# Ordering of the first token-list product on the Pool-written token numbers, with simplified bias-picker and gate-transpose hand-offs between Pool, DVE, PE and SP

A Trainium2 kernel in raw Bass, reviewed for correctness before it was run.

## The reference

~~~python
import math
import jax, jax.numpy as jnp
from jax import lax
import numpy as np
D_MODEL = 1024
BATCH = 1
SEQ = 512
DEPTH = 1
N_DIFF_HEADS = 4
DIFF_QK_DIM = 64
DIFF_V_DIM = 2 * DIFF_QK_DIM
DIFF_WIDTH = N_DIFF_HEADS * DIFF_V_DIM
N_RET_HEADS = 4
RET_QK_DIM = 64
RET_V_DIM = 2 * RET_QK_DIM
RET_WIDTH = N_RET_HEADS * RET_V_DIM
MIX_WIDTH = DIFF_WIDTH + RET_WIDTH
PROJ_SIZES = (
    N_DIFF_HEADS * 2 * DIFF_QK_DIM,
    N_DIFF_HEADS * 2 * DIFF_QK_DIM,
    DIFF_WIDTH,
    N_RET_HEADS * RET_QK_DIM,
    N_RET_HEADS * RET_QK_DIM,
    RET_WIDTH,
    RET_WIDTH,
)
PROJ_WIDTH = sum(PROJ_SIZES)
PROJ_SPLITS = tuple(int(s) for s in np.cumsum(PROJ_SIZES)[:-1])
ROPE_THETA = 10000.0
Q_BLOCK = 128
RET_CHUNK = 128
RMS_EPS = 1e-5
N_EXPERTS = 32
TOP_K = 4
D_FF_EXPERT = D_MODEL
SWIGLU_LIMIT = 7.0
SWIGLU_ALPHA = 1.702
MOE_BLOCK = 128
kernel_name = 'hybrid_diffattn_retention_moe'
def rms_norm(x, g):
    xf = x.astype(jnp.float32)
    y = xf * lax.rsqrt(jnp.mean(xf * xf, axis=-1, keepdims=True) + RMS_EPS)
    return (y * g.astype(jnp.float32)).astype(x.dtype)
def rope(x, positions):
    d = x.shape[-1]
    inv_freq = 1.0 / (ROPE_THETA ** (jnp.arange(0, d, 2, dtype=jnp.float32) / d))
    ang = positions.astype(jnp.float32)[..., None] * inv_freq
    ang = ang.reshape(ang.shape[:2] + (1,) * (x.ndim - 3) + (d // 2,))
    cos = jnp.concatenate([jnp.cos(ang), jnp.cos(ang)], axis=-1)
    sin = jnp.concatenate([jnp.sin(ang), jnp.sin(ang)], axis=-1)
    xf = x.astype(jnp.float32)
    x1, x2 = xf[..., : d // 2], xf[..., d // 2:]
    rot = jnp.concatenate([-x2, x1], axis=-1)
    return (xf * cos + rot * sin).astype(x.dtype)
def diff_attention(q, k, v, lam):
    B, S, H, _ = v.shape
    n_blocks = S // Q_BLOCK
    scale = DIFF_QK_DIM ** -0.5
    k_pos = jnp.arange(S)
    def block(i):
        start = i * Q_BLOCK
        qb = lax.dynamic_slice_in_dim(q, start, Q_BLOCK, axis=1)
        s = jnp.einsum('bqhmd,bkhmd->bhmqk', qb, k,
                       preferred_element_type=jnp.float32) * scale
        q_pos = start + jnp.arange(Q_BLOCK)
        causal = k_pos[None, :] <= q_pos[:, None]
        s = jnp.where(causal, s, -jnp.inf)
        p = jax.nn.softmax(s, axis=-1)
        a = p[:, :, 0] - lam * p[:, :, 1]
        return jnp.einsum('bhqk,bkhd->bqhd', a.astype(v.dtype), v)
    out = lax.map(block, jnp.arange(n_blocks))
    return jnp.moveaxis(out, 0, 1).reshape(B, S, H, v.shape[-1])
def retention(q, k, v, log_decay):
    B, S, H, dk = q.shape
    dv = v.shape[-1]
    C = RET_CHUNK
    nc = S // C
    q = q.reshape(B, nc, C, H, dk)
    k = (k * (dk ** -0.5)).reshape(B, nc, C, H, dk)
    v = v.reshape(B, nc, C, H, dv)
    idx = jnp.arange(C, dtype=jnp.float32)
    rel = idx[:, None] - idx[None, :]
    intra_decay = jnp.where(rel >= 0,
                            jnp.exp(log_decay[:, None, None] * jnp.maximum(rel, 0.0)),
                            0.0)
    scores = jnp.einsum('bnihd,bnjhd->bnhij', q, k,
                        preferred_element_type=jnp.float32) * intra_decay
    y_intra = jnp.einsum('bnhij,bnjhe->bnihe', scores, v.astype(jnp.float32))
    k_decay = jnp.exp(log_decay[None, :] * (C - 1 - idx)[:, None])
    kv = jnp.einsum('bnjhd,jh,bnjhe->bnhde', k.astype(jnp.float32), k_decay,
                    v.astype(jnp.float32))
    chunk_decay = jnp.exp(log_decay * C)[None, :, None, None]
    def step(state, kv_c):
        return chunk_decay * state + kv_c, state
    init = jnp.zeros((B, H, dk, dv), jnp.float32)
    _, prev = lax.scan(step, init, jnp.moveaxis(kv, 1, 0))
    prev = jnp.moveaxis(prev, 0, 1)
    q_decay = jnp.exp(log_decay[None, :] * (idx + 1.0)[:, None])
    y_cross = jnp.einsum('bnihd,ih,bnhde->bnihe', q.astype(jnp.float32), q_decay, prev)
    return (y_intra + y_cross).reshape(B, S, H, dv).astype(v.dtype)
def moe(x2d, w_router, b_router, w_in, b_in, w_out, b_out):
    N, D = x2d.shape
    logits = (x2d @ w_router).astype(jnp.float32) + b_router.astype(jnp.float32)
    top_val, top_idx = lax.top_k(logits, TOP_K)
    gates = jax.nn.softmax(top_val, axis=-1)
    NK = N * TOP_K
    e_flat = top_idx.reshape(NK)
    tok = jnp.arange(NK) // TOP_K
    order = jnp.argsort(e_flat)
    e_s = e_flat[order]
    tok_s = tok[order]
    g_s = gates.reshape(NK)[order]
    counts = jnp.bincount(e_flat, length=N_EXPERTS)
    offsets = jnp.cumsum(counts) - counts
    padded = ((counts + MOE_BLOCK - 1) // MOE_BLOCK) * MOE_BLOCK
    pad_end = jnp.cumsum(padded)
    pad_off = pad_end - padded
    dest = pad_off[e_s] + (jnp.arange(NK) - offsets[e_s])
    P = ((NK + MOE_BLOCK - 1) // MOE_BLOCK) * MOE_BLOCK + N_EXPERTS * MOE_BLOCK
    n_blk = P // MOE_BLOCK
    x_buf = jnp.zeros((P, D), x2d.dtype).at[dest].set(x2d[tok_s])
    blk_expert = jnp.minimum(
        jnp.searchsorted(pad_end, jnp.arange(n_blk) * MOE_BLOCK, side='right'),
        N_EXPERTS - 1)
    def expert_block(args):
        xb, e = args
        h = xb @ w_in[e] + b_in[e]
        glu = jnp.minimum(h[:, ::2], SWIGLU_LIMIT)
        lin = jnp.clip(h[:, 1::2], -SWIGLU_LIMIT, SWIGLU_LIMIT)
        act = glu * jax.nn.sigmoid(SWIGLU_ALPHA * glu) * (lin + 1.0)
        return act @ w_out[e] + b_out[e]
    y_buf = lax.map(expert_block,
                    (x_buf.reshape(n_blk, MOE_BLOCK, D), blk_expert)).reshape(P, D)
    y = y_buf[dest] * g_s[:, None].astype(y_buf.dtype)
    return jax.ops.segment_sum(y, tok_s, num_segments=N)
def setup_inputs(seed: int = 0) -> dict:
    key = jax.random.key(seed)
    ks = jax.random.split(key, 20)
    f32 = jnp.float32
    L = DEPTH
    x = jax.random.normal(ks[0], (BATCH, SEQ, D_MODEL), f32)
    positions = jnp.broadcast_to(jnp.arange(SEQ, dtype=jnp.int32), (BATCH, SEQ))
    norm1_g = 1.0 + 0.02 * jax.random.normal(ks[1], (L, D_MODEL), f32)
    w_in = jax.random.normal(ks[2], (L, D_MODEL, PROJ_WIDTH), f32) * D_MODEL ** -0.5
    lambda_q1 = 0.1 * jax.random.normal(ks[3], (L, DIFF_QK_DIM), f32)
    lambda_k1 = 0.1 * jax.random.normal(ks[4], (L, DIFF_QK_DIM), f32)
    lambda_q2 = 0.1 * jax.random.normal(ks[5], (L, DIFF_QK_DIM), f32)
    lambda_k2 = 0.1 * jax.random.normal(ks[6], (L, DIFF_QK_DIM), f32)
    diff_norm_g = 1.0 + 0.02 * jax.random.normal(ks[7], (L, DIFF_V_DIM), f32)
    ret_norm_g = 1.0 + 0.02 * jax.random.normal(ks[8], (L, N_RET_HEADS, RET_V_DIM), f32)
    w_o = jax.random.normal(ks[9], (L, MIX_WIDTH, D_MODEL), f32) * MIX_WIDTH ** -0.5
    norm2_g = 1.0 + 0.02 * jax.random.normal(ks[10], (L, D_MODEL), f32)
    w_router = jax.random.normal(ks[11], (L, D_MODEL, N_EXPERTS), f32) * D_MODEL ** -0.5
    b_router = 0.01 * jax.random.normal(ks[12], (L, N_EXPERTS), f32)
    w_moe_in = jax.random.normal(ks[13], (L, N_EXPERTS, D_MODEL, 2 * D_FF_EXPERT), f32) * D_MODEL ** -0.5
    b_moe_in = 0.01 * jax.random.normal(ks[14], (L, N_EXPERTS, 2 * D_FF_EXPERT), f32)
    w_moe_out = jax.random.normal(ks[15], (L, N_EXPERTS, D_FF_EXPERT, D_MODEL), f32) * D_FF_EXPERT ** -0.5
    b_moe_out = 0.01 * jax.random.normal(ks[16], (L, N_EXPERTS, D_MODEL), f32)
    norm_f_g = 1.0 + 0.02 * jax.random.normal(ks[17], (D_MODEL,), f32)
    return {'x': x, 'positions': positions, 'norm1_g': norm1_g, 'w_in': w_in,
            'lambda_q1': lambda_q1, 'lambda_k1': lambda_k1,
            'lambda_q2': lambda_q2, 'lambda_k2': lambda_k2,
            'diff_norm_g': diff_norm_g, 'ret_norm_g': ret_norm_g, 'w_o': w_o,
            'norm2_g': norm2_g, 'w_router': w_router, 'b_router': b_router,
            'w_moe_in': w_moe_in, 'b_moe_in': b_moe_in,
            'w_moe_out': w_moe_out, 'b_moe_out': b_moe_out, 'norm_f_g': norm_f_g}
def reference(x, positions, norm1_g, w_in, lambda_q1, lambda_k1, lambda_q2, lambda_k2,
              diff_norm_g, ret_norm_g, w_o, norm2_g, w_router, b_router,
              w_moe_in, b_moe_in, w_moe_out, b_moe_out, norm_f_g):
    B, S, D = x.shape
    log_decay = jnp.log(1.0 - 2.0 ** (-5.0 - jnp.arange(N_RET_HEADS, dtype=jnp.float32)))
    for l in range(DEPTH):
        h = rms_norm(x, norm1_g[l])
        proj = h @ w_in[l]
        dq, dk, dv, rq, rk, rv, rg = jnp.split(proj, PROJ_SPLITS, axis=-1)
        dq = rope(dq.reshape(B, S, N_DIFF_HEADS, 2, DIFF_QK_DIM), positions)
        dk = rope(dk.reshape(B, S, N_DIFF_HEADS, 2, DIFF_QK_DIM), positions)
        dv = dv.reshape(B, S, N_DIFF_HEADS, DIFF_V_DIM)
        lam_init = 0.8 - 0.6 * math.exp(-0.3 * l)
        lam = (jnp.exp(jnp.sum(lambda_q1[l].astype(jnp.float32) * lambda_k1[l].astype(jnp.float32)))
               - jnp.exp(jnp.sum(lambda_q2[l].astype(jnp.float32) * lambda_k2[l].astype(jnp.float32)))
               + lam_init)
        d_out = diff_attention(dq, dk, dv, lam)
        d_out = rms_norm(d_out, diff_norm_g[l]) * (1.0 - lam_init)
        rq = rope(rq.reshape(B, S, N_RET_HEADS, RET_QK_DIM), positions)
        rk = rope(rk.reshape(B, S, N_RET_HEADS, RET_QK_DIM), positions)
        rv = rv.reshape(B, S, N_RET_HEADS, RET_V_DIM)
        r_out = rms_norm(retention(rq, rk, rv, log_decay), ret_norm_g[l])
        r_out = r_out.reshape(B, S, RET_WIDTH) * jax.nn.silu(rg)
        mix = jnp.concatenate([d_out.reshape(B, S, DIFF_WIDTH), r_out], axis=-1)
        x = x + mix @ w_o[l]
        h2 = rms_norm(x, norm2_g[l]).reshape(B * S, D)
        y = moe(h2, w_router[l], b_router[l], w_moe_in[l], b_moe_in[l],
                w_moe_out[l], b_moe_out[l])
        x = x + y.reshape(B, S, D)
    return rms_norm(x, norm_f_g)
_drawn_inputs = setup_inputs
def setup_inputs(seed=0):
    import zlib
    import numpy as np
    out = dict(_drawn_inputs(seed))
    spreads = {}
    factors = {'lambda_q2': 8.0, 'b_moe_in': 8.0, 'b_moe_out': 8.0, 'norm_f_g': 2.881}
    for name, (base, spread) in spreads.items():
        noise = np.random.default_rng([zlib.crc32(name.encode()), seed]).standard_normal(out[name].shape)
        drawn = base * np.exp(spread * noise) if base else spread * noise
        out[name] = __import__('jax').numpy.asarray(drawn.astype(out[name].dtype))
    for name, factor in factors.items():
        out[name] = (out[name] * factor).astype(out[name].dtype)
    return out
~~~

## The kernel before

This version failed with a data race:

~~~text
RaceCondition: Single-core race (core 0)
READ(work) without proper synchronization with prior op WRITE(work) which is Pool instruction #44, but this READ is only synchronized with Pool instructions through #43.
Prior Instruction I-4764 :  PL TensorCopy wait:S[tokens_named]>=12 out=[dt.bfloat16@work_set+8992:[[43008, 128], [1, 8]]] in=[dt.float32@work_set+4488:[[21504, 128], [1, 8]]]  update:S[tokens_named]++1
Current Instruction I-2520 :  PE Matmult wait:S[first_list_step]>=1 out=[dt.float32@pair3_set+64:[[1024, 128], [1, 2]]] in=[dt.bfloat16@work_set+8992:[[43008, 128], [1, 2]], dt.bfloat16@work_set+20480:[[43008, 128], [1, 128]]] start_tensor_calc=True stop_tensor_calc=False tile_size=(128, 128) tile_position=(0, 0) 
~~~

Parts that the change does not touch are left out, as marked.

~~~python
from contextlib import ExitStack
import math
import numpy as np
import concourse.bass as bass
from concourse import mybir
F32 = mybir.dt.float32
F32R = mybir.dt.float32r
BF16 = mybir.dt.bfloat16
I32 = mybir.dt.int32
U32 = mybir.dt.uint32
ALU = mybir.AluOpType
ACT = mybir.ActivationFunctionType
AX_X = mybir.AxisListType.X
P = 128
SEQ = 512
D = 1024
NT = SEQ // P
KT = D // P
PROJ = 3072
EPS = 1e-5
CW = 256
NCHUNK = PROJ // CW
CQ, CK, CV, CRQ, CRK, CRV, CRG = 0, 512, 1024, 1536, 1792, 2048, 2560
NH = 4
DQ = 64
SCALE = DQ ** -0.5
LAM_INIT = 0.8 - 0.6 * math.exp(-0.3 * 0)
NE = 32
TOPK = 4
FF = 1024
LIMIT = 7.0
SWI_ALPHA = 1.702
RING = 12
W_RAW = 5
OUT_CHUNKS = KT // 2
WO_FROM = NCHUNK - W_RAW
N_SMALL = 5
KH = KT // 2
HALF = 1024
QUARTERS = KT // 2
CHUNKS = 12
DOWN, SECOND = 4, 8
RAW = 6
PARTS = 3
SLOTS = P
MAX_PASSES = SEQ * TOPK // SLOTS + NE - 1
IN_BLOCK = 8
BLOCKS = (MAX_PASSES - 1 + IN_BLOCK - 1) // IN_BLOCK
IN_TABLE = BLOCKS * IN_BLOCK + 3
STEPS_PER_PASS = 2
ACT_LIMIT = LIMIT / (1.0 + math.exp(-SWI_ALPHA * LIMIT))
NOWHERE = 2 * TOPK * SEQ
LIST_ROWS = NE * SEQ
ROPE_CHUNKS = (0, 1, 2, 3, 6, 7)
TWO_PI_A = 6.28125
TWO_PI_B = round((2 * math.pi - TWO_PI_A) * 2.0 ** 20) / 2.0 ** 20
TWO_PI_C = 2 * math.pi - TWO_PI_A - TWO_PI_B
PI_F = 3.1415925
MAGIC = 12582912.0
MASKED = -1.0e30
C_IDENT, C_DECAY, C_QDEC, C_KDEC, C_FREQ = 0, 128, 640, 896, 900
C_N = 932
# ... lines 63 to 80 left out
def build(nc, x, positions, norm1_g, w_in, lambda_q1, lambda_k1, lambda_q2, lambda_k2, diff_norm_g,
# ... lines 82 to 84 left out
    with ctx:
        def sb(name, shape, dt=F32):
            return ctx.enter_context(nc.sbuf_tensor(name, shape, dt))
        def sem(name):
            return ctx.enter_context(nc.semaphore(name))
        def sems(name, n):
            return [sem(f"{name}{i}") for i in range(n)]
        def wait(eng, semaphore, value):
            if not (isinstance(value, int) and value <= 0):
                eng.wait_ge(semaphore, value)
# ... lines 95 to 98 left out
        h2_dram = nc.dram_tensor("h2_rows", [SEQ, D], F32, kind="Internal").ap()
        lists_dram = nc.dram_tensor("slot_lists", [LIST_ROWS, 4], I32, kind="Internal").ap()
        y_dram = nc.dram_tensor("expert_rows", [SEQ * TOPK, D], F32, kind="Internal").ap()
        with nc.sbuf_tensor("ring_split", [P, RAW, 2 * HALF], F32R) as ring_split:
            pass
        ring = sb("ring", [P, RAW, KT, CW])
        with nc.sbuf_tensor("late_ring", [P, RING - RAW, KT, CW], F32) as late_ring:
# ... lines 106 to 108 left out
        with nc.sbuf_tensor("operands", [P, 20480], F32R) as operands:
# ... lines 110 to 136 left out
        def slot(n):
            return ring[:, n] if n < RAW else late_ring[:, n - RAW]
        def w(a, n, rows=P):
            return work[0:rows, a:a + n]
        proj = w(0, NT * PROJ).rearrange("p (i c) -> p i c", i=NT)
# ... lines 142 to 174 left out
        gate_parts = w(20672, NT * 3 * NE).rearrange("p (i a e) -> p i a e", i=NT, a=3)
        slot_number = w(4096, SLOTS)
        within = w(4224, NT * NE).rearrange("p (i e) -> p i e", i=NT)
        of_first = w(4352, NT * NE).rearrange("p (i e) -> p i e", i=NT)
# ... lines 179 to 183 left out
        counts_upto = w(4544, NE)
        first_slots = w(10240, NT * SLOTS // 2).bitcast(BF16).rearrange("p (i t) -> p i t", i=NT)
        entries = w(18944, NT * TOPK * 4).bitcast(I32).rearrange("p (i r c) -> p i r c", i=NT, r=TOPK)
        entry_at = w(19008, NT * TOPK).bitcast(I32).rearrange("p (i r) -> p i r", i=NT)
# ... lines 188 to 203 left out
        top8 = w(20128, 8)
        top8_f = w(20136, 8)
        top8_i = w(20144, 8).bitcast(U32)
        picked = w(20160, NT * NE).rearrange("p (i e) -> p i e", i=NT)
        expo = w(20288, NE)
        gates = w(20320, NT * NE).rearrange("p (i e) -> p i e", i=NT)
        rank = w(20448, NE)
        picked_bf = w(20480, NT * NE // 2).bitcast(BF16).rearrange("p (i e) -> p i e", i=NT)
        ones_row = w(20544, NE)
        expert_id = w(20608, NE)
        rstat = w(20640, 16)
        pass_number = w(21120, 1)
        expert_rows = w(21128, NE)
        junk_out = w(8192, D)
        def halves(a):
            return operands[:, a:a + KT * SLOTS].rearrange("p (k t) -> p k t", k=KT)
        xT_hi, xT_lo, actT_hi, actT_lo = (halves(n * KT * SLOTS) for n in range(4))
        sig = w(7680, HALF // 2)
        lin = w(8192, HALF // 2)
        act_rows = w(8704, HALF).rearrange("p (b c) -> p b c", b=2)
        y_rows = w(9728, D)
        b_in_parts = operands[:, 17920:17920 + FF]
        gf_row = w(12288, D)
        x_rows = w(13312, D)
        pick_bias = operands[:, 6144:6144 + 2 * SLOTS].rearrange("p (f t) -> p f t", f=2)
        raw = [ring[:, s].rearrange("p k c -> p (k c)").rearrange("p (k c) -> p k c", c=HALF) for s in range(RAW)]
        hi, lo = ([split[:, s].rearrange("p (k c) -> p k c", c=HALF) for s in range(a, a + PARTS)]
# ... lines 231 to 235 left out
        wo_hi = [rows_of(m) for m in (ring_split[:, (NCHUNK - 1) % W_RAW], ring_split[:, W_RAW], split[:, 0], split[:, PARTS])]
        parts = [(ring[:, s:s + 2] if s < RAW else late_ring[:, s - RAW:s - RAW + 2])
                 .rearrange("p a k c -> p (a k c)")
                 .rearrange("p (i c) -> p i c", i=NT) for s in (0, 2, 4, 6)]
        pair = [ctx.enter_context(nc.psum_tensor(f"pair{i}", [P, 2, 512], F32)) for i in range(4)]
# ... lines 241 to 375 left out
        class Chain:
# ... lines 377 to 381 left out
            def settle(self):
                wait(self.eng, self.sem, self.before + self.n)
        def for_all_partitions(row):
            return row.partition_broadcast(P)
# ... lines 386 to 425 left out
        def _(sp):
# ... lines 427 to 437 left out
            for q in range(OUT_CHUNKS):
                sp.wait_ge(w_hi_made, WO_FROM + q + 1)
                sp.wait_ge(w_lo_made, WO_FROM + q + 1)
                sp.dma_start(wo_raw[q], w_o_rows[q]).then_inc(wo_full[q], 16)
            def load(p, j, src):
                c = Step(p, j)
                sp.wait_ge(hi_made, c.number + (1 - RAW))
                sp.wait_ge(lo_made, c.number + (1 - RAW))
                sp.dma_start(raw[c.slot], src).then_inc(raw_full[c.slot], 16)
            def expert_of(p):
                return sp.value_load(at(pass_expert, p), min_val=0, max_val=NE - 1)
# ... lines 449 to 451 left out
                    load(p, k, up_chunk(e, 0, k))
                for k in range(QUARTERS):
                    load(p, DOWN + k, down_chunk(before, k))
                for k in range(QUARTERS):
                    load(p, SECOND + k, up_chunk(e, 1, k))
            def first_chunk(e, n):
                return up_chunk(e, n // QUARTERS, n % QUARTERS)
            for i in range(NT - 1):
                sp.wait_ge(h2_ready, i + 1)
                sp.dma_start(h2_dram[i * P:(i + 1) * P, :], h2_row[:, i, :]).then_inc(h2_stored, 16)
            sp.wait_ge(wo_done, NT)
            sp.wait_ge(b_out_split, 1)
            sp.wait_ge(b_in_split, 4)
            for n in range(RAW):
                sp.dma_start(raw[n], first_chunk(0, n)).then_inc(early_loaded, 16)
            load_pass_count(sp)
            first = expert_of(0)
            sp.wait_ge(early_loaded, 16 * RAW)
            with sp.If(first < 1):
                for n in range(RAW):
                    sp.sem_inc(raw_full[n], 16)
            with sp.Else():
                for n in range(RAW):
                    sp.dma_start(raw[n], first_chunk(first, n)).then_inc(raw_full[n], 16)
            sp.wait_ge(pool_passed, 1)
# ... lines 477 to 486 left out
            for r in range(TOPK):
                if r < TOPK - 1:
# ... lines 489 to 491 left out
                    sp.sem_inc(sp_passed, 1)
                else:
                    sp.wait_ge(chunk_used, all_used)
                sp.wait_ge(scattered, rows_out[r])
                rows = y_dram.rearrange("(i p r) c -> r p i c", p=P, r=TOPK)[r]
                if r < TOPK - 1:
                    sp.dma_start(parts[r], rows).then_inc(parts_loaded[r], 16)
                else:
                    for i in range(NT):
                        sp.dma_start(parts[r][:, i, :], rows[:, i, :]).then_inc(rows_loaded[i], 16)
            for i in range(NT):
                sp.wait_ge(out_ready, i + 1)
# ... lines 504 to 508 left out
        def _(pe):
# ... lines 510 to 542 left out
            for c in range(1, NCHUNK):
                pe.wait_ge(w_hi_made, c + 1)
                for i in range(NT):
                    u = c * NT + i
                    pe.wait_ge(proj_by_act if u % 2 == 0 else proj_by_dve, (u - 4) // 2 + 1)
                    dst, at_i, s = bank[u % 4][:, 0:CW], of_tile(i), c % PARTS
                    for k in range(KT):
# ... lines 550 to 557 left out
            for g in range(12):
# ... lines 559 to 561 left out
                if g >= 4:
                    pe.wait_ge(qk_by_act if g % 2 == 0 else qk_by_dve, (g - 4) // 2 + 1)
                for i in range(NT):
                    mm = pe.transpose(bank[4 + g % 4][:, i * P:(i + 1) * P], proj[:, i, col:col + P], ident)
# ... lines 566 to 603 left out
            NU = NT * NH
# ... lines 605 to 654 left out
            def mix_turn(i):
# ... lines 656 to 669 left out
                if i < 2:
                    ret_output(i + 2)
                    pe.wait_ge(ret_decayed, NT)
                    pe.wait_ge(ret_gated, 1 if i == 0 else 3)
                else:
                    pe.wait_ge(x2_ready, 2 * (i - 1))
# ... lines 676 to 699 left out
            def router(i):
                if i == 0:
                    pe.wait_ge(ret_gated, NT)
                else:
                    pe.wait_ge(logits_read, i)
                    pe.wait_ge(place_read, min(i, 2))
                    pe.wait_ge(gateT_ready, min(i, 2))
                for k in range(KT):
                    if k % 4 == 0:
# ... lines 709 to 726 left out
            def places(i):
                pe.wait_ge(picked_ready, i + 1)
                if i == 2:
                    pe.wait_ge(x2_ready, 2 * (i + 1))
                dst = bank[3] if i == 2 else bank[7]
                for j in range(i + 1):
                    mm = pe.matmul(dst[:, 0:NE], (utri_bf if j == i else ones_bf)[:, :], picked_bf[:, j, :],
                                   start=(j == 0), stop=(j == i))
                if i == NT - 1:
                    for j in range(NT):
                        mm = pe.matmul(dst[:, 64:64 + NE], ones_bf[:, :], picked_bf[:, j, :],
                                       start=(j == 0), stop=(j == NT - 1))
                if i < 2:
                    pe.wait_ge(gate_parts_ready, 2 * (i + 1))
                    mm = pe.transpose(bank[7][0:3 * NE, P:2 * P], gate_parts[:, i].rearrange("p a e -> p (a e)"), ident)
                mm.then_inc(place_ready, 1)
            def gate_transpose(i):
                pe.wait_ge(gate_parts_ready, 2 * (i + 1))
                pe.transpose(bank[2][0:3 * NE, (i - 2) * P:(i - 1) * P], gate_parts[:, i].rearrange("p a e -> p (a e)"),
                             ident).then_inc(gates_transposed, 1)
            bias_pair = (0, 0, 2, 1)
            def bias_product(i):
                pe.wait_ge(gateT_ready, i + 1)
                if i == 0:
                    pe.wait_ge(b_out_split, 1)
                if i == 3:
                    pe.wait_ge(gateT_ready, NT)
                    pe.wait_ge(place_read, NT)
                if i < 2:
                    pe.wait_ge(mixT_by_act, 2 * (i + 3))
                    pe.wait_ge(mixT_by_dve, 2 * (i + 3))
                for f in range(2):
                    pe.matmul(pair[bias_pair[i]][:, f, :], gateT[:, i * P:(i + 1) * P],
                              b_out_parts[:, f * 512:(f + 1) * 512], start=True, stop=True).then_inc(bias_out_product, 1)
            mix_turn(0)
            mix_high(0, range(KT))
            mix_low(0)
            mix_turn(1)
            mix_high(1, range(KT))
# ... lines 766 to 769 left out
                mix_turn(i)
                places(i - 2)
                mix_high(i, range(0, 4))
                bias_product(i - 2)
                mix_high(i, range(4, KT))
                router(i - 1)
                turn_logits(i - 1)
                mix_low(i)
            places(2)
            router(3)
            turn_logits(3)
            places(3)
            pe.wait_ge(first_list_step, 1)
            for j in range(NT):
                mm = pe.matmul(bank[6][:, 64:66], first_slots[:, j, :], token_parts_bf[:, j, :],
                               start=(j == 0), stop=(j == NT - 1))
            mm.then_inc(first_product, 1)
            def x_transposes(p, a):
                if a == 0:
                    pe.wait_ge(gathered, 16 * (p + 1))
                for k in range(KH):
                    mm = pe.transpose(bank[6 + a][:, k * P:(k + 1) * P],
                                      x_rows[:, (a * KH + k) * P:(a * KH + k + 1) * P], ident)
                mm.then_inc(x_transposed, 1)
            gate_transpose(2)
            gate_transpose(3)
            pe.wait_ge(diag_ready, 1)
            pe.matmul(bank[7][:, 128:128 + 2 * (IN_TABLE)], ones_bf[:, :],
                      pass_diag.rearrange("p a n -> p (a n)"), start=True, stop=True).then_inc(pass_rows, 1)
            x_transposes(0, 0)
            pe.wait_ge(table_ready, 2)
            x_transposes(0, 1)
            bias_product(2)
            bias_product(3)
            load_pass_count(pe)
            pe.wait_ge(b_in_split, 4)
            pe.wait_ge(bias_out_ready, 4)
            def product(p, j, dst, k0, left_hi, left_lo, start, stop):
                c = Step(p, j)
                pe.wait_ge(hi_made, c.number + 1)
                for k in range(2):
                    for f in range(2):
                        cols = slice(f * 512, (f + 1) * 512)
                        pe.matmul(dst[:, f, :], left_hi[:, k0 + k, :], hi[c.buffer][:, k, cols],
                                  start=(start and k == 0), stop=False)
                        pe.matmul(dst[:, f, :], left_lo[:, k0 + k, :], hi[c.buffer][:, k, cols],
                                  start=False, stop=False)
                pe.wait_ge(lo_made, c.number + 1)
                for k in range(2):
                    for f in range(2):
                        cols = slice(f * 512, (f + 1) * 512)
                        mm = pe.matmul(dst[:, f, :], left_hi[:, k0 + k, :], lo[c.buffer][:, k, cols],
                                       start=False, stop=(stop and k == 1))
                mm.then_inc(chunk_used, 1)
            def bias_of_half(g):
                for f in range(2):
                    pe.matmul(pair[g][:, f, :], pick_bias[:, f, :], b_in_parts[:, g * 512:(g + 1) * 512],
                              start=True, stop=False)
            def up(p, g, k):
                product(p, g * SECOND + k, pair[g], 2 * k, xT_hi, xT_lo, False, k == QUARTERS - 1)
            def down(p, j, k):
                product(p, j, pair[2], 2 * k, actT_hi, actT_lo, k == 0, k == QUARTERS - 1)
            def act_transposes(p, g):
                pe.wait_ge(act_ready, p * 2 + (g + 1))
                for n in range(4):
                    mm = pe.transpose(bank[7][:, n * P:(n + 1) * P], act_rows[:, g, n * P:(n + 1) * P], ident)
                mm.then_inc(act_transposed, 1)
            def first_half(p, before):
                pe.wait_ge(pick_ready, p * 2 + 2)
                if before:
                    pe.wait_ge(half_read, p * 2 - 1)
                bias_of_half(0)
                pe.wait_ge(xT_lo_made, p * 2 + 1)
                up(p, 0, 0)
                up(p, 0, 1)
                pe.wait_ge(xT_lo_made, p * 2 + 2)
                up(p, 0, 2)
                if before:
                    act_transposes(p - 1, 1)
                up(p, 0, 3)
            def second_half(p, before):
                if before:
                    pe.wait_ge(half_read, p * 2)
                else:
                    pe.wait_ge(bias_out_ready, 2 * NT)
                bias_of_half(1)
# ... lines 856 to 885 left out
        def _(act):
# ... lines 887 to 977 left out
            NU = NT * NH
# ... lines 979 to 1123 left out
        def _(dve):
# ... lines 1125 to 1159 left out
            chain.settle()
            dve.tensor_scalar(ang[:, 3], ang[:, 1], PI_F, -PI_F, ALU.min, ALU.max).then_inc(ang_ready, 1)
            dve.wait_ge(ang_ready, 1)
            chain(dve.scalar_tensor_tensor(ang[:, 4], ang[:, 3], -1.0, ang[:, 3], ALU.mult, ALU.max))
# ... lines 1164 to 1230 left out
            NU = NT * NH
# ... lines 1232 to 1297 left out
            def mix_evict(i):
                for a in range(2):
                    tiles = slice(4 * a, 4 * a + 4)
                    dve.wait_ge(mixT_by_act, 2 * i + a + 1)
                    dve.tensor_tensor(mixT_lo[:, i % 2, tiles, :], bank[a].rearrange("p (k t) -> p k t", k=4),
                                      mixT_hi[:, i % 2, tiles, :].bitcast(F32), ALU.subtract).then_inc(mixT_by_dve, 1)
            def read_places(i):
                dve.wait_ge(place_ready, i + 1)
                src = bank[3] if i == 2 else bank[7]
                dve.scalar_tensor_tensor(within[:, i, :], src[:, 0:NE], 1.0, picked[:, i, :], ALU.add, ALU.mult)\
                    .then_inc(place_read, 1)
                dve.wait_ge(place_read, i + 1)
            def place_entries(i):
                chain(dve.tensor_tensor(slot_of[:, i, :], within[:, i, :], expert_base, ALU.add))
                chain.settle()
                for a, of_expert_at in enumerate((slot_of, gates)):
                    chain(dve.tensor_tensor(chosen[:, a], of_rank, of_expert_at[:, i, :].unsqueeze(1).to_broadcast([P, TOPK, NE]),
                                            ALU.mult))
                chain.settle()
# ... lines 1317 to 1320 left out
                dve.wait_ge(entries_ready, 2 * (i + 1))
            def split_gates(i):
                high = gate_parts[:, i, 0::2, :].bitcast(F32R)
                dve.tensor_copy(high, gates[:, i, :].unsqueeze(1).to_broadcast([P, 2, NE])).then_inc(gate_parts_ready, 1)
                dve.wait_ge(gate_parts_ready, 2 * i + 1)
                dve.tensor_tensor(gate_parts[:, i, 1, :], gates[:, i, :], gate_parts[:, i, 0, :], ALU.subtract)\
                    .then_inc(gate_parts_ready, 1)
            def copy_gates(i):
                if i < 2:
                    dve.wait_ge(place_ready, i + 1)
                    src = bank[7][0:3 * NE, P:2 * P]
                else:
                    dve.wait_ge(gates_transposed, i - 1)
                    src = bank[2][0:3 * NE, (i - 2) * P:(i - 1) * P]
                dve.tensor_copy(gateT[:, i * P:(i + 1) * P], src).then_inc(gateT_ready, 1)
            def add_bias(i):
                for f in range(2):
                    n = 2 * i + f
                    dve.wait_ge(bias_out_product, n + 1)
                    dve.wait_ge(x2_ready, 2 * (i + 1))
                    half = resid[:, i, f * 512:(f + 1) * 512]
                    dve.tensor_tensor(half, half, pair[(0, 0, 2, 1)[i]][:, f, :], ALU.add).then_inc(bias_out_ready, 1)
            mix_evict(0)
            gate(1)
            att_norm(2)
            att_norm(3)
            mix_evict(1)
# ... lines 1348 to 1405 left out
            turned_by_dve(0)
            dve.wait_ge(tokens_named, 12)
            choose(0)
            weigh(0)
# ... lines 1410 to 1413 left out
            for i in range(1, NT - 1):
# ... lines 1415 to 1424 left out
                if i == 1:
                    split_gates(1)
                    dve.wait_ge(biases_rounded, 2)
                    for low in (slice(NE, 2 * NE), slice(3 * NE, 4 * NE)):
                        dve.tensor_tensor(b_in_parts[low, :], b_in_rows[low, :], b_in_parts[low, :].bitcast(F32),
                                          ALU.subtract).then_inc(b_in_split, 1)
            add_to_residual(NT - 1)
            turned_by_dve(NT - 1)
# ... lines 1433 to 1444 left out
            chain.settle()
            chain(dve.tensor_tensor(of_first, within, first_expert.unsqueeze(1).to_broadcast([P, NT, NE]), ALU.mult))
            chain.settle()
            chain(dve.tensor_reduce(first_at, of_first, AX_X, ALU.add))
            chain.settle()
            dve.tensor_tensor(first_slots, slot_number.unsqueeze(1).to_broadcast([P, NT, SLOTS]),
                              first_at.unsqueeze(2).to_broadcast([P, NT, SLOTS]), ALU.is_equal).then_inc(first_list_step, 1)
            chain(dve.tensor_scalar(n_passes, expert_count, 0.0, None, ALU.is_gt))
            chain.settle()
# ... lines 1454 to 1460 left out
            split_gates(3)
            for n in range(SLOTS, SEQ, SLOTS):
                chain(dve.scalar_tensor_tensor(n_passes, expert_count, float(n), n_passes, ALU.is_gt, ALU.add))
                chain.settle()
# ... lines 1465 to 1471 left out
            chain(dve.tensor_reduce(pass_col[:, 0:1], earlier, AX_X, ALU.add))
            chain(dve.tensor_tensor(n_passes, earlier, cum_passes, ALU.mult))
            chain.settle()
            chain(dve.tensor_reduce(pass_col[:, 1:2], n_passes, AX_X, ALU.max))
            chain.settle()
            chain(dve.tensor_tensor(pass_col[:, 2:3], pass_number, pass_col[:, 1:2], ALU.subtract))
            chain.settle()
            near = cst[:, C_IDENT:C_IDENT + IN_TABLE]
            chain(dve.tensor_scalar(pass_diag[:, 0, :], near, pass_col[:, 0:1], float(NE - 1), ALU.mult, ALU.min))
            dve.tensor_scalar(pass_diag[:, 1, :], near, pass_col[:, 2:3], float(SEQ // SLOTS - 1), ALU.mult, ALU.min)\
                .then_inc(diag_ready, 1)
            copy_gates(2)
            copy_gates(3)
            dve.wait_ge(pass_rows, 1)
            chain(dve.tensor_scalar(pass_step, bank[7][0:1, 128 + IN_TABLE:128 + 2 * IN_TABLE], float(SLOTS), None, ALU.mult))
            chain.settle()
            chain(dve.scalar_tensor_tensor(pass_list[:, :], bank[7][0:1, 128:128 + IN_TABLE], float(SEQ), pass_step,
                                           ALU.mult, ALU.add))
            dve.tensor_copy(pass_expert[:, :], bank[7][0:1, 128:128 + IN_TABLE]).then_inc(table_ready, 1)
            dve.wait_ge(table_ready, 2)
            chain.settle()
            def make_lo(p, j):
                c = Step(p, j)
                dve.wait_ge(hi_made, c.number + 1)
                dve.tensor_tensor(lo[c.buffer], raw[c.slot], hi[c.buffer].bitcast(F32), ALU.subtract).then_inc(lo_made, 1)
            def x_lo(p, a):
                dve.wait_ge(xT_hi_made, p * 2 + (a + 1))
                tiles = slice(a * KH, (a + 1) * KH)
                dve.tensor_tensor(xT_lo[:, tiles, :], bank[6 + a].rearrange("p (k t) -> p k t", k=KH),
                                  xT_hi[:, tiles, :].bitcast(F32), ALU.subtract).then_inc(xT_lo_made, 1)
            def swiglu(p, g):
                glu, shifted = (pair[g].rearrange("p b (c a) -> p a b c", a=2)[:, a] for a in range(2))
                gate, line, result = (m.rearrange("p (b c) -> p b c", b=2) for m in (sig, lin, act_rows[:, g, :]))
                dve.wait_ge(sig_ready, p * 2 + (g + 1))
                chain(dve.tensor_scalar(line, shifted, LIMIT + 1.0, 1.0 - LIMIT, ALU.min, ALU.max))
                dve.scalar_tensor_tensor(gate, glu, LIMIT, gate, ALU.min, ALU.mult).then_inc(half_read, 1)
                chain.settle()
                dve.wait_ge(half_read, p * 2 + (g + 1))
                dve.scalar_tensor_tensor(result, gate, ACT_LIMIT, line, ALU.min, ALU.mult).then_inc(act_ready, 1)
            def act_lo(p, g):
                dve.wait_ge(actT_hi_made, p * 2 + (g + 1))
                tiles = slice(g * KH, (g + 1) * KH)
                dve.tensor_tensor(actT_lo[:, tiles, :], bank[7].rearrange("p (k t) -> p k t", k=KH),
                                  actT_hi[:, tiles, :].bitcast(F32), ALU.subtract).then_inc(actT_lo_made, 1)
# ... lines 1516 to 1560 left out
            def add_part(r, i):
                dve.wait_ge(parts_loaded[r] if r < TOPK - 1 else rows_loaded[i], 16 if r < TOPK - 1 else 32)
                if r:
                    dve.wait_ge(sum_ready, (r - 1) * NT + i + 1)
# ... lines 1565 to 1588 left out
        def _(pool):
# ... lines 1590 to 1594 left out
            for dst, src in small:
                pool.dma_start(dst, src).then_inc(small_loaded, 16)
            pool.wait_ge(qk_transposed, 12)
            pool.wait_ge(const_loaded, 48)
# ... lines 1599 to 1614 left out
            pool.wait_ge(late_loaded[1], 32)
            pool.tensor_tensor(w_router_sb, w_router_sb, g2_col.unsqueeze(2).to_broadcast([P, KT, NE]), ALU.mult)\
                .then_inc(router_scaled, 1)
            pool.wait_ge(late_loaded[2], 64)
            pool.tensor_scalar(b_in_rows[:, 1::2], b_in_rows[:, 1::2], 1.0, None, ALU.add).then_inc(b_in_shifted, 1)
            pool.wait_ge(ret_gated, NT)
            pool.wait_ge(ret_root, NT)
            pool.iota(no_entries, [[0, LIST_ROWS // P * 4]], base=NOWHERE, channel_multiplier=0).then_inc(tokens_named, 1)
            pool.wait_ge(tokens_named, 1)
            pool.memset(no_entries.rearrange("p (n c) -> p n c", c=4)[:, :, 2].bitcast(F32), 0.0).then_inc(tokens_named, 1)
            pool.iota(entries[:, :, :, 0], [[P, NT], [0, TOPK]], base=0, channel_multiplier=1).then_inc(tokens_named, 1)
            pool.iota(entries[:, :, :, 1], [[TOPK * P, NT], [1, TOPK]], base=0, channel_multiplier=TOPK)\
                .then_inc(tokens_named, 1)
            pool.iota(nth, [[1, TOPK]], base=1, channel_multiplier=0,
                      allow_small_or_imprecise_dtypes=True).then_inc(tokens_named, 1)
            pool.iota(expert_base, [[SEQ, NE]], base=-1, channel_multiplier=0,
                      allow_small_or_imprecise_dtypes=True).then_inc(tokens_named, 1)
            pool.wait_ge(tokens_named, 2)
            pool.dma_start(lists_dram.rearrange("(p n) c -> p (n c)", p=P), no_entries).then_inc(entries_cleared, 16)
            pool.iota(expert_id, [[1, NE]], base=0, channel_multiplier=0,
                      allow_small_or_imprecise_dtypes=True).then_inc(tokens_named, 1)
            pool.iota(pass_number, [[1, 1]], base=0, channel_multiplier=1,
                      allow_small_or_imprecise_dtypes=True).then_inc(tokens_named, 1)
            pool.memset(ones_row, 1.0).then_inc(tokens_named, 1)
            pool.iota(slot_number, [[1, SLOTS]], base=1, channel_multiplier=0,
                      allow_small_or_imprecise_dtypes=True).then_inc(tokens_named, 1)
            pool.iota(token_parts[:, :, 0], [[P, NT]], base=-NOWHERE, channel_multiplier=0,
                      allow_small_or_imprecise_dtypes=True).then_inc(tokens_named, 1)
            pool.iota(token_parts[:, :, 1], [[0, NT]], base=0, channel_multiplier=1,
                      allow_small_or_imprecise_dtypes=True).then_inc(tokens_named, 1)
            pool.wait_ge(tokens_named, 12)
            pool.tensor_copy(token_parts_bf, token_parts).then_inc(tokens_named, 1)
            for n in range(4):
                wait(pool, experts_listed, n)
                pool.tensor_copy(expert_rows[n * NE:(n + 1) * NE, :],
                                 cst[n * NE:(n + 1) * NE, C_IDENT + n * NE:C_IDENT + (n + 1) * NE]).then_inc(experts_listed, 1)
            pool.wait_ge(experts_listed, 4)
            def place_entries(i):
                pool.wait_ge(entries_ready, 2 * (i + 1))
                for r in range(TOPK):
                    pool.indirect_dma_start(out=lists_dram, in_=entries[:, i, r, :], in_offset=None,
                                            out_offset=bass.IndirectOffsetOnAxis(ap=entry_at[:, i, r:r + 1], axis=0))\
                        .then_inc(entries_placed, 16)
            pool.wait_ge(entries_cleared, 16)
            for i in range(NT - 1):
                place_entries(i)
            pool.wait_ge(logits_ready, NT)
            pool.memset(x_rows, 0.0).then_inc(tokens_named, 1)
            pool.wait_ge(tokens_named, 14)
            pool.wait_ge(h2_stored, 16 * NT)
            pool.dma_start(gf_row, for_all_partitions(norm_f_g)).then_inc(gf_loaded, 16)
            for still in (pick_bias[2 * NE:P, 0, :], pick_bias[0:2 * NE, 1, :]):
                pool.memset(still.bitcast(F32), 0.0).then_inc(b_in_split, 1)
            def expert_of(p):
                return pool.value_load(at(pass_expert, p), min_val=0, max_val=NE - 1)
            def list_of(p):
                row = pool.value_load(at(pass_list, p), min_val=0, max_val=LIST_ROWS - SLOTS)
                return lists_dram[bass.ds(row, SLOTS), :]
            def pick(p, e):
                if not (isinstance(p, int) and p == 0):
                    pool.wait_ge(chunk_used, Step(p - 1, SECOND).number + 1)
                    pool.sem_inc(pool_passed, 1)
                for f in range(2):
                    rows = slice(2 * NE * f, 2 * NE * (f + 1))
                    col = expert_rows[rows, e:e + 1] if isinstance(e, int) else expert_rows[rows, bass.ds(e, 1)]
                    pool.tensor_copy(pick_bias[rows, f, :], col.to_broadcast([2 * NE, SLOTS])).then_inc(pick_ready, 1)
            def load_tokens(p, n):
                if n is None:
                    pool.wait_ge(gathered, 16 * p)
                    pool.sem_inc(pool_passed, 1)
                c = n or 0
                pool.dma_start(token_next[:, c:c + 1], list_of(p)[:, 0:1]).then_inc(tokens_loaded, 16)
            def load_list(p):
                if not (isinstance(p, int) and p == 0):
                    pool.wait_ge(scattered, p * 16)
                    pool.sem_inc(pool_passed, 1)
                pool.dma_start(list_cur[:, :], list_of(p)[:, 1:3]).then_inc(list_loaded, 16)
            def gather(p, n=0):
                if isinstance(p, int) and p == 0:
                    pool.wait_ge(first_list_step, 2)
                else:
                    pool.wait_ge(tokens_loaded, 16 * p)
                    pool.wait_ge(x_transposed, 2 * p)
                pool.sem_inc(pool_passed, 1)
                pool.indirect_dma_start(out=x_rows, out_offset=None, in_=h2_dram,
                                        in_offset=bass.IndirectOffsetOnAxis(ap=token_next[:, n:n + 1], axis=0),
                                        bounds_check=SEQ - 1, oob_is_err=False).then_inc(gathered, 16)
            def scatter(p):
                pool.wait_ge(down_banks_free, p + 2)
                pool.sem_inc(pool_passed, 1)
                pool.indirect_dma_start(out=y_dram, in_=y_rows, in_offset=None,
                                        out_offset=bass.IndirectOffsetOnAxis(ap=dest_cur, axis=0),
                                        bounds_check=SEQ * TOPK - 1, oob_is_err=False).then_inc(scattered, 16)
            def one_pass(p):
                following = expert_of(p + 1)
                scatter(p - 1)
                pick(p + 1, following)
                load_list(p)
                load_tokens(p + 2, None)
                gather(p + 2)
            with nc.allow_non_contiguous_dma(reason="a few hundred words"):
                gather(0)
                place_entries(NT - 1)
                pool.wait_ge(table_ready, 2)
                first = expert_of(0)
                pool.wait_ge(experts_listed, 4)
                pick(0, first)
                load_pass_count(pool)
                pool.wait_ge(entries_placed, 16 * NT * TOPK)
                load_tokens(1, 1)
                load_list(0)
                gather(1, 1)
                load_tokens(2, None)
                following = expert_of(1)
                pick(1, following)
                gather(2)
                by_pass(pool, one_pass)
                done = after_last(pool)
# ... lines 1733 to 1735 left out
_INS = ["x", "positions", "norm1_g", "w_in", "lambda_q1", "lambda_k1", "lambda_q2", "lambda_k2", "diff_norm_g",
        "ret_norm_g", "w_o", "norm2_g", "w_router", "b_router", "w_moe_in", "b_moe_in", "w_moe_out", "b_moe_out",
        "norm_f_g"]
def kernel(**inputs):
# ... lines 1740 to 1745 left out
    for name in _INS:
        a = _np.ascontiguousarray(inputs[name])
        arrays[f"in_{name}"] = a
        args.append(nc.dram_tensor(f"in_{name}", a.shape, _mybir.dt.from_np(a.dtype), kind="ExternalInput").ap())
    out = nc.dram_tensor("out", (1, SEQ, D), F32, kind="ExternalOutput").ap()
# ... lines 1751 to 1754 left out
~~~

## The change

The change makes PE wait until Pool has converted the token numbers to bf16 before it multiplies them with the first pass's slot matrix. It also gives `expert_rows` two zero-padded planes. One Pool copy per pass then writes the whole bias picker, the two separate clears of `pick_bias` go away, and `pick_ready` counts one per pass. The last two gate transposes are evacuated by a single DVE copy, so `gateT_ready` ends at three.

~~~diff
--- before.py
+++ after.py
@@ -212,9 +212,9 @@
         ones_row = w(20544, NE)
         expert_id = w(20608, NE)
         rstat = w(20640, 16)
         pass_number = w(21120, 1)
-        expert_rows = w(21128, NE)
+        expert_rows = w(21128, 2 * NE).rearrange("p (f e) -> p f e", f=2)
         junk_out = w(8192, D)
         def halves(a):
             return operands[:, a:a + KT * SLOTS].rearrange("p (k t) -> p k t", k=KT)
         xT_hi, xT_lo, actT_hi, actT_lo = (halves(n * KT * SLOTS) for n in range(4))
@@ -460,9 +460,9 @@
                 sp.wait_ge(h2_ready, i + 1)
                 sp.dma_start(h2_dram[i * P:(i + 1) * P, :], h2_row[:, i, :]).then_inc(h2_stored, 16)
             sp.wait_ge(wo_done, NT)
             sp.wait_ge(b_out_split, 1)
-            sp.wait_ge(b_in_split, 4)
+            sp.wait_ge(b_in_split, 2)
             for n in range(RAW):
                 sp.dma_start(raw[n], first_chunk(0, n)).then_inc(early_loaded, 16)
             load_pass_count(sp)
             first = expert_of(0)
@@ -745,13 +745,12 @@
                 pe.transpose(bank[2][0:3 * NE, (i - 2) * P:(i - 1) * P], gate_parts[:, i].rearrange("p a e -> p (a e)"),
                              ident).then_inc(gates_transposed, 1)
             bias_pair = (0, 0, 2, 1)
             def bias_product(i):
-                pe.wait_ge(gateT_ready, i + 1)
+                pe.wait_ge(gateT_ready, min(i + 1, 3))
                 if i == 0:
                     pe.wait_ge(b_out_split, 1)
                 if i == 3:
-                    pe.wait_ge(gateT_ready, NT)
                     pe.wait_ge(place_read, NT)
                 if i < 2:
                     pe.wait_ge(mixT_by_act, 2 * (i + 3))
                     pe.wait_ge(mixT_by_dve, 2 * (i + 3))
@@ -778,8 +777,9 @@
             places(2)
             router(3)
             turn_logits(3)
             places(3)
+            pe.wait_ge(tokens_named, 13)
             pe.wait_ge(first_list_step, 1)
             for j in range(NT):
                 mm = pe.matmul(bank[6][:, 64:66], first_slots[:, j, :], token_parts_bf[:, j, :],
                                start=(j == 0), stop=(j == NT - 1))
@@ -801,9 +801,9 @@
             x_transposes(0, 1)
             bias_product(2)
             bias_product(3)
             load_pass_count(pe)
-            pe.wait_ge(b_in_split, 4)
+            pe.wait_ge(b_in_split, 2)
             pe.wait_ge(bias_out_ready, 4)
             def product(p, j, dst, k0, left_hi, left_lo, start, stop):
                 c = Step(p, j)
                 pe.wait_ge(hi_made, c.number + 1)
@@ -834,9 +834,9 @@
                 for n in range(4):
                     mm = pe.transpose(bank[7][:, n * P:(n + 1) * P], act_rows[:, g, n * P:(n + 1) * P], ident)
                 mm.then_inc(act_transposed, 1)
             def first_half(p, before):
-                pe.wait_ge(pick_ready, p * 2 + 2)
+                pe.wait_ge(pick_ready, p + 1)
                 if before:
                     pe.wait_ge(half_read, p * 2 - 1)
                 bias_of_half(0)
                 pe.wait_ge(xT_lo_made, p * 2 + 1)
@@ -1329,11 +1329,11 @@
                 if i < 2:
                     dve.wait_ge(place_ready, i + 1)
                     src = bank[7][0:3 * NE, P:2 * P]
                 else:
-                    dve.wait_ge(gates_transposed, i - 1)
-                    src = bank[2][0:3 * NE, (i - 2) * P:(i - 1) * P]
-                dve.tensor_copy(gateT[:, i * P:(i + 1) * P], src).then_inc(gateT_ready, 1)
+                    dve.wait_ge(gates_transposed, 2)
+                    src = bank[2][0:3 * NE, 0:2 * P]
+                dve.tensor_copy(gateT[:, i * P:(i + (1 if i < 2 else 2)) * P], src).then_inc(gateT_ready, 1)
             def add_bias(i):
                 for f in range(2):
                     n = 2 * i + f
                     dve.wait_ge(bias_out_product, n + 1)
@@ -1480,9 +1480,8 @@
             chain(dve.tensor_scalar(pass_diag[:, 0, :], near, pass_col[:, 0:1], float(NE - 1), ALU.mult, ALU.min))
             dve.tensor_scalar(pass_diag[:, 1, :], near, pass_col[:, 2:3], float(SEQ // SLOTS - 1), ALU.mult, ALU.min)\
                 .then_inc(diag_ready, 1)
             copy_gates(2)
-            copy_gates(3)
             dve.wait_ge(pass_rows, 1)
             chain(dve.tensor_scalar(pass_step, bank[7][0:1, 128 + IN_TABLE:128 + 2 * IN_TABLE], float(SLOTS), None, ALU.mult))
             chain.settle()
             chain(dve.scalar_tensor_tensor(pass_list[:, :], bank[7][0:1, 128:128 + IN_TABLE], float(SEQ), pass_step,
@@ -1643,13 +1642,14 @@
             pool.iota(token_parts[:, :, 1], [[0, NT]], base=0, channel_multiplier=1,
                       allow_small_or_imprecise_dtypes=True).then_inc(tokens_named, 1)
             pool.wait_ge(tokens_named, 12)
             pool.tensor_copy(token_parts_bf, token_parts).then_inc(tokens_named, 1)
+            pool.memset(expert_rows, 0.0).then_inc(experts_listed, 1)
             for n in range(4):
-                wait(pool, experts_listed, n)
-                pool.tensor_copy(expert_rows[n * NE:(n + 1) * NE, :],
+                pool.wait_ge(experts_listed, n + 1)
+                pool.tensor_copy(expert_rows[n * NE:(n + 1) * NE, n // 2, :],
                                  cst[n * NE:(n + 1) * NE, C_IDENT + n * NE:C_IDENT + (n + 1) * NE]).then_inc(experts_listed, 1)
-            pool.wait_ge(experts_listed, 4)
+            pool.wait_ge(experts_listed, 5)
             def place_entries(i):
                 pool.wait_ge(entries_ready, 2 * (i + 1))
                 for r in range(TOPK):
                     pool.indirect_dma_start(out=lists_dram, in_=entries[:, i, r, :], in_offset=None,
@@ -1662,10 +1662,8 @@
             pool.memset(x_rows, 0.0).then_inc(tokens_named, 1)
             pool.wait_ge(tokens_named, 14)
             pool.wait_ge(h2_stored, 16 * NT)
             pool.dma_start(gf_row, for_all_partitions(norm_f_g)).then_inc(gf_loaded, 16)
-            for still in (pick_bias[2 * NE:P, 0, :], pick_bias[0:2 * NE, 1, :]):
-                pool.memset(still.bitcast(F32), 0.0).then_inc(b_in_split, 1)
             def expert_of(p):
                 return pool.value_load(at(pass_expert, p), min_val=0, max_val=NE - 1)
             def list_of(p):
                 row = pool.value_load(at(pass_list, p), min_val=0, max_val=LIST_ROWS - SLOTS)
@@ -1673,12 +1671,10 @@
             def pick(p, e):
                 if not (isinstance(p, int) and p == 0):
                     pool.wait_ge(chunk_used, Step(p - 1, SECOND).number + 1)
                     pool.sem_inc(pool_passed, 1)
-                for f in range(2):
-                    rows = slice(2 * NE * f, 2 * NE * (f + 1))
-                    col = expert_rows[rows, e:e + 1] if isinstance(e, int) else expert_rows[rows, bass.ds(e, 1)]
-                    pool.tensor_copy(pick_bias[rows, f, :], col.to_broadcast([2 * NE, SLOTS])).then_inc(pick_ready, 1)
+                col = expert_rows[:, :, e:e + 1] if isinstance(e, int) else expert_rows[:, :, bass.ds(e, 1)]
+                pool.tensor_copy(pick_bias, col.to_broadcast([P, 2, SLOTS])).then_inc(pick_ready, 1)
             def load_tokens(p, n):
                 if n is None:
                     pool.wait_ge(gathered, 16 * p)
                     pool.sem_inc(pool_passed, 1)
@@ -1716,9 +1712,9 @@
                 gather(0)
                 place_entries(NT - 1)
                 pool.wait_ge(table_ready, 2)
                 first = expert_of(0)
-                pool.wait_ge(experts_listed, 4)
+                pool.wait_ge(experts_listed, 5)
                 pick(0, first)
                 load_pass_count(pool)
                 pool.wait_ge(entries_placed, 16 * NT * TOPK)
                 load_tokens(1, 1)
~~~

## The check

The check is the build for the chip, then a run in the instruction-level simulator with its race detector on. The run must end, and the outputs must be finite and agree with the reference within bounds. The ways it can end:

A. it passes
B. a data race: two accesses to the same memory (SBUF, PSUM or DRAM) that nothing orders, a PSUM bank conflict among them
C. a semaphore race: a wait that different increments can meet, or an increment or clear that is not ordered with a wait and can change what the wait sees
D. deadlock or hang: instructions wait on each other for ever, whether the build finds the cycle, the simulator stops, or the run times out
E. NaN or inf turns up in an output or on the way
F. wrong values: finite, but they differ from the reference by more than the check allows
G. a read of memory that was never written or still holds another tile's data, or an access out of bounds
H. the build refuses the kernel: no space, an operand or instruction that the hardware rules do not allow, or a check of the builder such as low-precision accumulation
I. the chip stops the program with an error

## The review, before the run

**The reported race.** Pool's increments of `tokens_named` in program order are:
- `no_entries` 1 and 2, `entries` 3 and 4, `nth` 5, `expert_base` 6
- `expert_id` 7, `pass_number` 8, `ones_row` 9, `slot_number` 10
- `token_parts` 11 and 12, the copy to `token_parts_bf` 13, the `x_rows` memset 14

`pe.wait_ge(tokens_named, 13)` therefore names exactly the copy that was unordered. All increments come from Pool in order, so no other increment can stand in for it. Pool needs nothing later from PE to reach 13, so there is no cycle. DVE's wait for 12 still covers `slot_number`.

**`expert_rows`.** The memset raises `experts_listed` to 1. The four copies wait for 1, 2, 3 and 4 and end at 5, and both later waits ask for 5. Each overwrite of the cleared area is thus ordered even on one engine.
- Partitions 0–63 get their identity block in plane 0 and partitions 64–127 in plane 1. The other halves are zero. This is what the old clears plus two partial copies produced, so `bias_of_half` sums the same rows.
- The area grows to words 21128–21191. The race report shows a `work` row of 21504 words, so it fits. The visible names do not overlap it, though some definitions are left out.

**`pick_bias`.** The source `[P, 2, 1]` broadcasts to `[P, 2, SLOTS]` with step 0 on the last dimension, and the register offset is bounded to 0–31. Every byte is now written by each pick, so none is left uninitialised.
- The first write moves later than the old memsets, behind `table_ready` 2, so earlier users of that area are no less ordered.
- Reuse: pick(p) waits for `chunk_used` at `Step(p - 1, SECOND).number + 1`. That comes after `bias_of_half(1)` of the previous pass, the last reader.
- `pick_ready` gains one per pick and `first_half` waits for `p + 1`. Pass 0 needs 1 and pass 1 needs 2, which agrees.

**`b_in_split`.** Only DVE's two low-part subtractions increment it now, and SP and PE wait for 2. DVE waited for `biases_rounded` first, so the high parts are covered. PE's order after Pool's picker comes from `pick_ready`.

**SP's early ring load.** This deserves the least trust. The old count of 4 also ordered SP behind Pool's waits for `logits_ready` NT and `h2_stored` 64. With 2, SP may load all six `raw` slots sooner. Any ring reader beyond those covered by `wo_done`, `b_out_split` and DVE's split would now race. The explicit waits look like the full set of ring users; `wo_hi` has two ring slots. The layout of `h2_row` and the router weights is not shown, so some risk stays.

**Gate transposes.** PE puts tiles 2 and 3 in columns 0–127 and 128–255 of `bank[2]`. DVE waits for `gates_transposed` 2 and copies columns 0–255 to `gateT` columns 256–511.
- The Trainium skill's PSUM page says two engines on one bank and quadrant collide even at different columns. Waiting for both transposes keeps DVE's read off PE's second write.
- `gateT_ready` ends at 3. Products 2 and 3 wait for 3, so `pair[1]`, which contains `bank[2]`, is overwritten only after the copy. Its other bank is guarded by `place_read` NT.
- The router's waits need at most 2. PE issues both transposes before its `diag_ready` wait, and DVE's `split_gates(3)` precedes the copy, so nothing waits in a circle.

**First pass.** Token parts are multiples of 128 from -4096 to -3712 and 0–127, all exact in bf16. `bank[6]` is rewritten only after `gathered` 16, which follows `first_list_step` 2. Gather 1 waits for `x_transposed` 2 before replacing `x_rows`.

A left-out wait for an old count (`b_in_split` 4, `gateT_ready` 4) would hang, but every visible one was updated.

Chances: A 67%, B 14%, C 2%, D 5%, E 1%, F 4%, G 3%, H 3%, I 1%.

Forecast: A

## The result

The version passed the check. It also gave the right result on a Trainium2 chip.

## Why

**The named race is closed by one wait.** The earlier run decides this. Its report put the PE matmul's read of `token_parts_bf` after Pool instruction #43, but not after #44. Instruction #44 was the copy with `wait:S[tokens_named]>=12`, which raises the semaphore to 13.

The weaker order is consistent with a detour through DVE. DVE waits `dve.wait_ge(tokens_named, 12)`, and PE then waits `first_list_step`. That chain covers `token_parts` but not its bf16 copy.

`pe.wait_ge(tokens_named, 13)` names the copy itself. Pool makes all the increments in program order, so 13 cannot be reached without it. A wait for 12 would only have restated the order the failed run already had.

**`expert_rows` is cleared, then filled.** The memset gives `experts_listed` 1, and each copy waits `n + 1`. The semaphore ends at 5, which both later waits ask for. The plane index `n // 2` puts partitions 0–63 in plane 0 and 64–127 in plane 1, and the rest stays zero. With plane 0 for every copy, `bias_of_half` would pick the wrong rows (not run). The area ends at word 21192, and the race report shows a row step of 21504.

**One copy per pass replaces two copies per pass and two one-time clears.** `pool.tensor_copy(pick_bias, col.to_broadcast([P, 2, SLOTS]))` writes every word of the picker. `pick_ready` therefore gains one per pass, and PE waits `p + 1`. Left at `p * 2 + 2`, PE would wait for 2 in pass 0. The second increment comes only from the next pick, which waits for `chunk_used` from PE's own pass. That would be a deadlock (not run).

**`b_in_split` is now DVE's alone.** Its two subtractions give 2, and SP and PE both wait for 2. A wait left at 4 would never be met (not run). The lower count also drops the incidental order of SP behind Pool's later work. The pass shows that the other waits before `early_loaded` were enough in this run. The left-out lines do not let every ring reader be listed.

**The last two gate transposes share one evacuation.** Both PE transposes write `bank[2]`, in columns 0–127 and 128–255. DVE waits `gates_transposed` 2 and copies columns 0–255 into `gateT` columns 256–511.

Before, `copy_gates(2)` waited only for 1, so nothing shown ordered its read against PE's second transpose. Whether that version would have been stopped there is not settled, because it failed earlier.

`gateT_ready` ends at 3. `min(i + 1, 3)` makes products 2 and 3 both wait for the joint copy. A wait for `NT` would have hung PE (not run).

In code order, PE issues both transposes before its `diag_ready` wait. DVE runs `split_gates(3)` before `diag_ready` and before `copy_gates(2)`. In the lines shown, neither engine waits here for something the other issues only later.

**Numbers.** The token parts are small multiples of 128 and integers up to 127, which bf16 holds exactly. The picker holds only 0 and 1. The arithmetic of the products is unchanged.

## On a chip

The Trainium skill's PSUM page says that the hardware reports two engines on one PSUM bank and quadrant at once as an error instead of arbitrating. For this version the reported right result on a Trainium2 chip speaks against that for the run made; other inputs and timings are not shown.

## The review in hindsight

The forecast was right. The deciding step was counting Pool's `tokens_named` increments to find that `pe.wait_ge(tokens_named, 13)` "names exactly the copy that was unordered". The matching counts for `experts_listed`, `pick_ready`, `b_in_split` and `gateT_ready` then ruled out, for the waits that are printed, the hangs that changed counts invite.

The place it trusted least, SP's early ring load, held. It was rightly left as a risk, since the layouts it depends on are not printed.

Two points were thinner. The review did not say why PE had been ordered through #43, which fits DVE's wait for 12 carried on through `first_list_step`. It also noted that waiting for both transposes avoids a bank collision, without saying that the old `copy_gates(2)` lacked that order.

## What to carry to other kernels

When a consumer's order comes through another engine's wait, check the count that engine waited for: here 12 covered the source data but not the converted copy, which was increment 13. When a change merges instructions or drops increments, recount every wait on that semaphore and look for order the old count gave by accident. Where two writes share a PSUM bank and quadrant, check that the reader waits for both or that the second write waits for the reader, because different columns do not keep engines apart.
